# A change to a kernel

A Trainium2 kernel in Tile. Each change is traced through the code before it is run; then its result is given, and at the end why.

## The reference

~~~python
import jax
import jax.numpy as jnp
from jax import lax
import numpy as np
D_MODEL = 2048
BATCH = 1
SEQ = 512
DEPTH = 1
GRID_W = 64
N_MIXERS = 2
N_NA_LAYERS = (DEPTH + N_MIXERS - 1) // N_MIXERS
N_MLA_LAYERS = DEPTH // N_MIXERS
RMS_EPS = 1e-6
NA_HEADS = 16
NA_HEAD_DIM = 128
NA_WIDTH = NA_HEADS * NA_HEAD_DIM
NA_KH_MAX = 8
NA_KW = 16
MLA_HEADS = 16
Q_LORA_RANK = 512
KV_LORA_RANK = 512
QK_NOPE_DIM = 128
QK_ROPE_DIM = 64
QK_HEAD_DIM = QK_NOPE_DIM + QK_ROPE_DIM
V_HEAD_DIM = 128
MLA_WIDTH = MLA_HEADS * V_HEAD_DIM
MLA_IN_DIM = Q_LORA_RANK + KV_LORA_RANK + QK_ROPE_DIM + MLA_WIDTH
ROPE_THETA = 10000.0
Q_BLOCK = 128
kernel_name = "hybrid_na_mla_sandwich_encoder"
def rms_norm(x, g):
    xf = x.astype(jnp.float32)
    y = xf * lax.rsqrt(jnp.mean(xf * xf, axis=-1, keepdims=True) + RMS_EPS)
    return (y * g.astype(jnp.float32)).astype(x.dtype)
def rope_tables(length):
    inv_freq = 1.0 / (ROPE_THETA ** (jnp.arange(0, QK_ROPE_DIM, 2, dtype=jnp.float32) / QK_ROPE_DIM))
    ang = jnp.arange(length, dtype=jnp.float32)[:, None] * inv_freq[None, :]
    return jnp.cos(ang), jnp.sin(ang)
def apply_rope(x, cos, sin):
    xf = x.astype(jnp.float32)
    x1, x2 = xf[..., 0::2], xf[..., 1::2]
    c, s = cos[None, :, None, :], sin[None, :, None, :]
    out = jnp.stack([x1 * c - x2 * s, x1 * s + x2 * c], axis=-1)
    return out.reshape(x.shape).astype(x.dtype)
def neighbourhood_attention(q, k, v, rpb):
    B, L, H, Dh = q.shape
    rows = L // GRID_W
    kh = min(NA_KH_MAX, rows)
    kw = NA_KW
    qg = q.reshape(B, rows, GRID_W, H, Dh)
    kg = k.reshape(B, rows, GRID_W, H, Dh)
    vg = v.reshape(B, rows, GRID_W, H, Dh)
    col = jnp.arange(GRID_W)
    col_start = jnp.clip(col - kw // 2, 0, GRID_W - kw)
    col_idx = col_start[:, None] + jnp.arange(kw)[None, :]
    dc = col_idx - col[:, None] + (kw - 1)
    scale = Dh ** -0.5
    def one_row(r):
        row_start = jnp.clip(r - kh // 2, 0, rows - kh)
        k_rows = lax.dynamic_slice_in_dim(kg, row_start, kh, axis=1)
        v_rows = lax.dynamic_slice_in_dim(vg, row_start, kh, axis=1)
        k_nb = jnp.take(k_rows, col_idx, axis=2)
        v_nb = jnp.take(v_rows, col_idx, axis=2)
        q_r = lax.dynamic_index_in_dim(qg, r, axis=1, keepdims=False)
        s = jnp.einsum('bqhd,bxqyhd->bhqxy', q_r, k_nb).astype(jnp.float32) * scale
        dr = row_start + jnp.arange(kh) - r + (NA_KH_MAX - 1)
        bias = rpb[:, dr[None, :, None], dc[:, None, :]]
        s = s + bias[None].astype(jnp.float32)
        p = jax.nn.softmax(s.reshape(B, H, GRID_W, kh * kw), axis=-1)
        p = p.reshape(B, H, GRID_W, kh, kw).astype(v.dtype)
        return jnp.einsum('bhqxy,bxqyhd->bqhd', p, v_nb)
    out = lax.map(one_row, jnp.arange(rows))
    return jnp.transpose(out, (1, 0, 2, 3, 4)).reshape(B, L, H * Dh)
def dense_attention(q, k, v, scale):
    B, L, H, Dq = q.shape
    Dv = v.shape[-1]
    nb = L // Q_BLOCK
    qb = jnp.transpose(q.reshape(B, nb, Q_BLOCK, H, Dq), (1, 0, 2, 3, 4))
    def one_block(qi):
        s = jnp.einsum('bqhd,bkhd->bhqk', qi, k).astype(jnp.float32) * scale
        p = jax.nn.softmax(s, axis=-1).astype(v.dtype)
        return jnp.einsum('bhqk,bkhd->bqhd', p, v)
    o = lax.map(one_block, qb)
    return jnp.transpose(o, (1, 0, 2, 3, 4)).reshape(B, L, H * Dv)
def na_mixer(h, w_in, rpb):
    B, L, _ = h.shape
    q, k, v, z = jnp.split(h @ w_in, 4, axis=-1)
    shp = (B, L, NA_HEADS, NA_HEAD_DIM)
    o = neighbourhood_attention(q.reshape(shp), k.reshape(shp), v.reshape(shp), rpb)
    return o, z
def mla_mixer(h, w_in, q_norm, w_q_b, kv_norm, w_kv_b):
    B, L, _ = h.shape
    splits = [Q_LORA_RANK, Q_LORA_RANK + KV_LORA_RANK, Q_LORA_RANK + KV_LORA_RANK + QK_ROPE_DIM]
    c_q, c_kv, k_rope, z = jnp.split(h @ w_in, splits, axis=-1)
    q = (rms_norm(c_q, q_norm) @ w_q_b).reshape(B, L, MLA_HEADS, QK_HEAD_DIM)
    kv = (rms_norm(c_kv, kv_norm) @ w_kv_b).reshape(B, L, MLA_HEADS, QK_NOPE_DIM + V_HEAD_DIM)
    cos, sin = rope_tables(L)
    q = jnp.concatenate([q[..., :QK_NOPE_DIM], apply_rope(q[..., QK_NOPE_DIM:], cos, sin)], axis=-1)
    k_r = apply_rope(k_rope[:, :, None, :], cos, sin)
    k = jnp.concatenate([kv[..., :QK_NOPE_DIM],
                         jnp.broadcast_to(k_r, (B, L, MLA_HEADS, QK_ROPE_DIM))], axis=-1)
    v = kv[..., QK_NOPE_DIM:]
    o = dense_attention(q, k, v, QK_HEAD_DIM ** -0.5)
    return o, z
def setup_inputs(seed: int = 0) -> dict:
    key = jax.random.key(seed)
    ks = jax.random.split(key, 13)
    def w(k, shape, fan_in):
        return jax.random.normal(k, shape, jnp.float32) * fan_in ** -0.5
    def gain(k, shape):
        return 1.0 + 0.05 * jax.random.normal(k, shape, jnp.float32)
    return {
        "x": jax.random.normal(ks[0], (BATCH, SEQ, D_MODEL), jnp.float32),
        "norm_pre": gain(ks[1], (DEPTH, D_MODEL)),
        "norm_post": gain(ks[2], (DEPTH, D_MODEL)),
        "na_w_in": w(ks[3], (N_NA_LAYERS, D_MODEL, 4 * NA_WIDTH), D_MODEL),
        "na_rpb": 0.1 * jax.random.normal(ks[4], (N_NA_LAYERS, NA_HEADS, 2 * NA_KH_MAX - 1, 2 * NA_KW - 1), jnp.float32),
        "na_w_out": w(ks[5], (N_NA_LAYERS, NA_WIDTH, D_MODEL), NA_WIDTH),
        "mla_w_in": w(ks[6], (N_MLA_LAYERS, D_MODEL, MLA_IN_DIM), D_MODEL),
        "mla_q_norm": gain(ks[7], (N_MLA_LAYERS, Q_LORA_RANK)),
        "mla_w_q_b": w(ks[8], (N_MLA_LAYERS, Q_LORA_RANK, MLA_HEADS * QK_HEAD_DIM), Q_LORA_RANK),
        "mla_kv_norm": gain(ks[9], (N_MLA_LAYERS, KV_LORA_RANK)),
        "mla_w_kv_b": w(ks[10], (N_MLA_LAYERS, KV_LORA_RANK, MLA_HEADS * (QK_NOPE_DIM + V_HEAD_DIM)), KV_LORA_RANK),
        "mla_w_out": w(ks[11], (N_MLA_LAYERS, MLA_WIDTH, D_MODEL), MLA_WIDTH),
    }
def reference(x, norm_pre, norm_post, na_w_in, na_rpb, na_w_out, mla_w_in, mla_q_norm,
              mla_w_q_b, mla_kv_norm, mla_w_kv_b, mla_w_out):
    for i in range(DEPTH):
        h = rms_norm(x, norm_pre[i])
        j = i // N_MIXERS
        if i % N_MIXERS == 0:
            o, z = na_mixer(h, na_w_in[j], na_rpb[j])
            w_out = na_w_out[j]
        else:
            o, z = mla_mixer(h, mla_w_in[j], mla_q_norm[j], mla_w_q_b[j], mla_kv_norm[j], mla_w_kv_b[j])
            w_out = mla_w_out[j]
        y = (o * jax.nn.silu(z)) @ w_out
        x = x + rms_norm(y, norm_post[i])
    return x
_drawn_inputs = setup_inputs
def setup_inputs(seed=0):
    import zlib
    import numpy as np
    out = dict(_drawn_inputs(seed))
    spreads = {}
    factors = {}
    for name, (base, spread) in spreads.items():
        noise = np.random.default_rng([zlib.crc32(name.encode()), seed]).standard_normal(out[name].shape)
        drawn = base * np.exp(spread * noise) if base else spread * noise
        out[name] = jnp.asarray(drawn.astype(out[name].dtype))
    for name, factor in factors.items():
        out[name] = (out[name] * factor).astype(out[name].dtype)
    return out
~~~

## The kernel

This version passes the check below.

~~~python
from contextlib import ExitStack
import numpy as np
import concourse.bass as bass
import concourse.tile as tile
from concourse import mybir
from concourse._compat import with_exitstack
from concourse.masks import make_identity
F32 = mybir.dt.float32
F32R = mybir.dt.float32r
AF = mybir.ActivationFunctionType
ALU = mybir.AluOpType
P = 128
D = 2048
L = 512
GRID_W = 64
ROWS = L // GRID_W
HEADS = 16
HD = 128
KW = 16
KT = D // P
EPS = 1e-6
SCALE = HD ** -0.5
NEG = -1.0e30
CK = 2
TBL = 48
@with_exitstack
def na_block(ctx: ExitStack, tc: tile.TileContext, xT, x, gpre, gpost, w_in, w_out, rpb, mask, out):
    nc = tc.nc
    PSUM = bass.MemoryType.PSUM
    cp = ctx.enter_context(tc.tile_pool(name="cp", bufs=1))
    wp = ctx.enter_context(tc.tile_pool(name="wp", bufs=3))
    hp = ctx.enter_context(tc.tile_pool(name="hp", bufs=KT))
    ap = ctx.enter_context(tc.tile_pool(name="ap", bufs=2))
    sp = ctx.enter_context(tc.tile_pool(name="sp", bufs=2))
    pm = ctx.enter_context(tc.tile_pool(name="pm", bufs=1, space=PSUM))
    px = ctx.enter_context(tc.tile_pool(name="px", bufs=1, space=PSUM))
    def big(name, dt=F32):
        return ap.tile([P, L], dt, tag="big", name=name, bufs=15)
    gcol = cp.tile([P, KT], F32, name="gcol")
    nc.scalar.dma_start(gcol, gpre)
    ident = cp.tile([P, P], F32, name="ident")
    make_identity(nc, ident)
    ones = cp.tile([P, P], F32, name="ones")
    nc.gpsimd.memset(ones, 1.0)
    mhalf = cp.tile([P, 4], F32, name="mhalf")
    nc.gpsimd.memset(mhalf, -0.5)
    mask_sb = cp.tile([P, 3, 256], F32, name="mask_sb")
    nc.gpsimd.dma_start(mask_sb, mask)
    rstd_b = cp.tile([P, L], F32, name="rstd_b")
    edge = {}
    for par in range(2):
        edge[par, 0] = cp.tile([P, 256], F32, name=f"p0_{par}")
        nc.gpsimd.memset(edge[par, 0][:, 0:64], 0.0)
        edge[par, 3] = cp.tile([P, 256], F32, name=f"p3_{par}")
        nc.gpsimd.memset(edge[par, 3][:, 192:256], 0.0)
    def load_bias(h):
        raw = sp.tile([P, 7 * TBL + 32], F32, tag="braw", name=f"braw{h}")
        src = bass.AP(rpb.tensor, rpb.offset + h * 15 * TBL, [[1, 16], [TBL, 8], [1, 7 * TBL + 32]])
        nc.gpsimd.dma_start(raw, src)
        bm = sp.tile([P, 3, 256], F32, tag="bm", name=f"bm{h}")
        rev = bass.AP(raw.tensor, raw.offset + 7 * TBL + 31, [raw.ap[0], [-1, 32], [-TBL, 8]])
        for i in range(3):
            nc.vector.tensor_tensor(
                bm[:, i, :].rearrange("p (a b) -> p a b", b=8),
                rev,
                mask_sb[:, i, :].rearrange("p (a b) -> p a b", b=8),
                ALU.add,
            )
        return bm
    def load_w(src, n, name):
        raw = wp.tile([P, CK, L], F32, tag="raw", name=f"raw_{name}")
        nc.sync.dma_start(raw[:, :n, :], src)
        return raw
    def split_w(raw, n, name):
        hi = wp.tile([P, CK, L], F32R, tag="hi", name=f"hi_{name}")
        lo = wp.tile([P, CK, L], F32R, tag="lo", name=f"lo_{name}")
        nc.scalar.copy(hi[:, :n, :], raw[:, :n, :])
        nc.vector.tensor_tensor(lo[:, :n, :], raw[:, :n, :], hi[:, :n, :].bitcast(F32), ALU.subtract)
        return hi, lo
    def split(src, name, alloc=None):
        alloc = alloc or (lambda nm: big(nm, F32R))
        hi, lo = alloc(f"{name}h"), alloc(f"{name}l")
        nc.scalar.copy(hi, src)
        nc.vector.tensor_tensor(lo, src, hi.bitcast(F32), ALU.subtract)
        return hi, lo
    def mm3(o, a, b, start, stop):
        ah, al = a
        bh, bl = b
        nc.tensor.matmul(o, ah, bh, start=start, stop=False)
        nc.tensor.matmul(o, ah, bl, start=False, stop=False)
        nc.tensor.matmul(o, al, bh, start=False, stop=stop)
    hT = []
    acc = ap.tile([P, L], F32, tag="acc", name="acc", bufs=1)
    def take_x(raw, k0, n):
        for j in range(n):
            k = k0 + j
            hi = hp.tile([P, L], F32R, tag="hi", name=f"hth{k}")
            lo = hp.tile([P, L], F32R, tag="lo", name=f"htl{k}")
            nc.scalar.activation(hi, raw[:, j, :], AF.Copy, scale=gcol[:, k : k + 1])
            nc.vector.scalar_tensor_tensor(
                lo, raw[:, j, :], gcol[:, k : k + 1], hi.bitcast(F32), ALU.mult, ALU.subtract
            )
            hT.append((hi, lo))
    def square_x(raw, k0, n):
        for j in range(n):
            if k0 + j == 0:
                nc.scalar.activation(acc, raw[:, j, :], AF.Square)
            else:
                sq = big(f"sq{k0 + j}")
                nc.scalar.activation(sq, raw[:, j, :], AF.Square)
                nc.vector.tensor_tensor(acc, acc, sq, ALU.add)
    def finish_rstd():
        pc = px.tile([P, 4], F32, tag="T", name="pc")
        for t in range(4):
            nc.tensor.matmul(pc[:, t : t + 1], acc[:, t * P : (t + 1) * P], ones[:, 0:1], start=True, stop=True)
        ms = cp.tile([P, 4], F32, name="ms")
        nc.vector.tensor_scalar(ms, pc, 1.0 / D, EPS, ALU.mult, ALU.add)
        rc = cp.tile([P, 4], F32, name="rc")
        nc.gpsimd.tensor_tensor(rc, ms, mhalf, ALU.pow)
        dg = big("dg")
        for t in range(4):
            nc.vector.tensor_scalar(dg[:, t * P : (t + 1) * P], ident, rc[:, t : t + 1], None, ALU.mult)
        pb = px.tile([P, L], F32, tag="O", name="pb")
        nc.tensor.matmul(pb, ones, dg, start=True, stop=True)
        nc.scalar.copy(rstd_b, pb)
    g_raw = []
    def evac_q(ps, h):
        q = big(f"q{h}")
        nc.vector.scalar_tensor_tensor(q, ps, SCALE, rstd_b, ALU.mult, ALU.mult)
        return split(q, f"q{h}")
    def evac_k(ps, h):
        k = big(f"k{h}")
        nc.vector.tensor_tensor(k, ps, rstd_b, ALU.mult)
        return split(k, f"k{h}")
    def evac_v(ps, h):
        v = big(f"v{h}")
        nc.vector.tensor_tensor(v[:, 64:], ps[:, : L - 64], rstd_b[:, : L - 64], ALU.mult)
        nc.vector.tensor_tensor(v[:, :64], ps[:, L - 64 :], rstd_b[:, L - 64 :], ALU.mult)
        return v
    def evac_z(ps, h):
        z = big(f"z{h}")
        nc.vector.tensor_tensor(z, ps, rstd_b, ALU.mult)
        return z
    def gate(z, h):
        e = big(f"e{h}")
        nc.scalar.activation(e, z, AF.Exp, scale=-1.0)
        nc.vector.tensor_scalar(e, e, 1.0, None, ALU.add)
        nc.vector.reciprocal(e, e)
        nc.vector.tensor_tensor(z, z, e, ALU.mult)
    WIN = {0: (0, 64), 1: (64, 256), 2: (192, 0), 3: (256, 192)}
    VALID = {0: (64, 256), 1: (0, 256), 2: (0, 256), 3: (0, 192)}
    def scores(st):
        h = st["h"]
        qh, ql = st["q"]
        kh, kl = st["k"]
        st["s"] = {}
        for a, order in ((0, (0, 1)), (1, (3, 2))):
            s = px.tile([P, L], F32, tag="S", name=f"s{h}_{a}", bufs=2)
            for i in order:
                tok, col = WIN[i]
                mm3(
                    s[:, col : col + 256],
                    (qh[:, i * P : (i + 1) * P], ql[:, i * P : (i + 1) * P]),
                    (kh[:, tok : tok + 256], kl[:, tok : tok + 256]),
                    True,
                    True,
                )
            st["s"][a] = s
    def softmax(st):
        h, bm = st["h"], st["bm"]
        mx = sp.tile([P, 4], F32, tag="mx", name=f"mx{h}")
        sm = sp.tile([P, 4], F32, tag="sm", name=f"sm{h}")
        tt = {}
        for i in (0, 1, 3, 2):
            a = i // 2
            s = st["s"][a]
            lo, hi = VALID[i]
            base = 256 * (i % 2)
            t = sp.tile([P, 256], F32, tag="t", name=f"t{h}_{i}", bufs=4)
            nc.vector.tensor_tensor_reduce(
                out=t[:, lo:hi],
                in0=s[:, base + lo : base + hi],
                in1=bm[:, (0, 1, 1, 2)[i], lo:hi],
                op0=ALU.add,
                op1=ALU.max,
                scale=1.0,
                scalar=-3.0e38,
                accum_out=mx[:, i : i + 1],
            )
            tt[i] = t
        nm = sp.tile([P, 4], F32, tag="nm", name=f"nm{h}")
        nc.vector.tensor_scalar(nm, mx, -1.0, None, ALU.mult)
        st["p"] = {}
        for i in range(4):
            lo, hi = VALID[i]
            if i in (0, 3):
                p = edge[h % 2, i]
            else:
                p = sp.tile([P, 256], F32, tag=f"p{i}", name=f"p{h}_{i}")
            nc.scalar.activation(
                p[:, lo:hi], tt[i][:, lo:hi], AF.Exp, bias=nm[:, i : i + 1], accum_out=sm[:, i : i + 1]
            )
            st["p"][i] = p
        rs = sp.tile([P, 4], F32, tag="rs", name=f"rs{h}")
        nc.vector.reciprocal(rs, sm)
        for i in range(4):
            lo, hi = VALID[i]
            p = st["p"][i]
            nc.vector.tensor_scalar(p[:, lo:hi], p[:, lo:hi], rs[:, i : i + 1], None, ALU.mult)
    def v_tiles(st):
        h, v = st["h"], st["vT"]
        pt = px.tile([P, L], F32, tag="T", name=f"vt{h}")
        for j in range(4):
            nc.tensor.transpose(pt[:, j * P : (j + 1) * P], v[:, j * P : (j + 1) * P], ident)
        st["v"] = split(pt, f"vv{h}")
    def p_tiles(st, a):
        h, p = st["h"], st["p"]
        src = (((0, 0), (3, 1), (0, 1), (1, 0)), ((1, 1), (2, 0), (2, 1), (3, 0)))[a]
        pt = px.tile([P, L], F32, tag="T", name=f"pt{h}_{a}")
        for j, (i, half) in enumerate(src):
            nc.tensor.transpose(pt[:, j * P : (j + 1) * P], p[i][:, half * P : (half + 1) * P], ident)
        st["pt", a] = split(pt, f"pt{h}_{a}")
    def pv(st):
        h = st["h"]
        vh, vl = st["v"]
        o = px.tile([P, L], F32, tag="O", name=f"o{h}")
        first = True
        for j, a, half, dst in (
            (0, 0, 0, bass.AP(o.tensor, o.offset, [o.ap[0], [3 * P, 2], [1, P]])),
            (2, 1, 0, o[:, P : 3 * P]),
            (1, 0, 1, o[:, 0 : 2 * P]),
            (3, 1, 1, o[:, 2 * P : 4 * P]),
        ):
            ph, pl = st["pt", a]
            v = (vh[:, j * P : (j + 1) * P], vl[:, j * P : (j + 1) * P])
            m = slice(half * 256, half * 256 + 256)
            for n, (l, r) in enumerate(((v[0], ph), (v[0], pl), (v[1], ph))):
                rr = r[:, m]
                if j == 0:
                    rr = rr.rearrange("p (a b) -> p a b", b=P)
                nc.tensor.matmul(dst, l, rr, start=first, stop=(j == 3 and n == 2), skip_group_check=True)
                first = False
        g = ap.tile([P, L], F32, tag="g", name=f"g{h}", bufs=HEADS)
        nc.vector.tensor_tensor(g, o, st["z"], ALU.mult)
        g_raw.append(g)
    state = None
    hooks = {
        0: lambda st: (v_tiles(st), scores(st), softmax(st), gate(st["z"], st["h"])),
        3: lambda st: p_tiles(st, 0),
        4: lambda st: p_tiles(st, 1),
        6: pv,
    }
    for h in range(HEADS):
        if h == 0:
            plan = [1, 1] + [CK] * ((KT - 2) // CK)
        else:
            plan = [CK] * (KT // CK)
        banks = [pm.tile([P, L], F32, tag=f"u{u}", name=f"u{u}_{h}") for u in range(4)]
        st = {"h": h}
        k0 = 0
        xs = []
        for c, n in enumerate(plan):
            if h == 0:
                xr = wp.tile([P, CK, L], F32, tag="raw", name=f"xr{c}")
                nc.sync.dma_start(xr[:, :n, :], xT[k0 : k0 + n].rearrange("k p t -> p k t"))
                take_x(xr, k0, n)
            raw = load_w(w_in[h, k0 : k0 + n].rearrange("k p c -> p k c"), n, f"{h}_{c}")
            if c == 2:
                st["bm"] = load_bias(h)
            hi, lo = split_w(raw, n, f"{h}_{c}")
            if h == 0:
                square_x(xr, k0, n)
            for u in range(4):
                cs = slice(u * P, (u + 1) * P)
                for j in range(n):
                    k = k0 + j
                    mm3(banks[u], (hi[:, j, cs], lo[:, j, cs]), hT[k], k == 0, k == KT - 1)
            k0 += n
            if state is not None and c in hooks:
                hooks[c](state)
        if h == 0:
            finish_rstd()
        st["q"] = evac_q(banks[0], h)
        st["k"] = evac_k(banks[1], h)
        st["vT"] = evac_v(banks[2], h)
        st["z"] = evac_z(banks[3], h)
        state = st
    g_split = []
    def split_g(h):
        g_split.append(
            split(
                g_raw[h],
                f"g{h}",
                lambda nm: hp.tile([P, L], F32R, tag="hi" if nm.endswith("h") else "lo", name=f"s{nm}"),
            )
        )
    for h in range(HEADS - 1):
        split_g(h)
    ss = [cp.tile([P, 4], F32, name=f"ss{t}") for t in range(4)]
    yg = {}
    gp = []
    out_v = out.rearrange("(r c) d -> c r d", c=GRID_W)
    x_v = x.rearrange("(r c) d -> c r d", c=GRID_W)
    xres = {}
    for n in range(4):
        banks = [pm.tile([P, L], F32, tag=f"u{t}", name=f"y{t}_{n}") for t in range(4)]
        ns = slice(n * L, (n + 1) * L)
        gb = big(f"gpost{n}")
        nc.gpsimd.dma_start(gb, gpost[ns].partition_broadcast(P))
        for c in range(KT // CK):
            k0 = c * CK
            raw = load_w(w_out[k0 * P : (k0 + CK) * P, ns].rearrange("(k p) c -> p k c", p=P), CK, f"o{n}_{c}")
            hi, lo = split_w(raw, CK, f"o{n}_{c}")
            if n == 0 and c == 7:
                split_g(HEADS - 1)
            for t in range(4):
                ts = slice(t * P, (t + 1) * P)
                for j in range(CK):
                    k = k0 + j
                    gh, gl = g_split[k]
                    mm3(banks[t], (gh[:, ts], gl[:, ts]), (hi[:, j, :], lo[:, j, :]), k == 0, k == KT - 1)
            if n == 0 and c in hooks:
                hooks[c](state)
        for t in range(4):
            sq = big(f"ysq{n}_{t}")
            nc.scalar.activation(sq, banks[t], AF.Square, accum_out=ss[t][:, n : n + 1])
            y = ap.tile([P, L], F32, tag="g", name=f"yg{n}_{t}", bufs=HEADS)
            nc.vector.tensor_tensor(y, banks[t], gb, ALU.mult)
            yg[n, t] = y
    for t in range(4):
        tot = cp.tile([P, 1], F32, name=f"tot{t}")
        nc.vector.reduce_sum(tot, ss[t], axis=mybir.AxisListType.X)
        ms = cp.tile([P, 1], F32, name=f"yms{t}")
        nc.vector.tensor_scalar(ms, tot, 1.0 / D, EPS, ALU.mult, ALU.add)
        rc = cp.tile([P, 1], F32, name=f"yrc{t}")
        nc.gpsimd.tensor_tensor(rc, ms, mhalf[:, 0:1], ALU.pow)
        for n in range(4):
            ns = slice(n * L, (n + 1) * L)
            xr = big(f"xres{t}_{n}")
            nc.sync.dma_start(xr, x_v[16 * t : 16 * t + 16, :, ns])
            nc.vector.scalar_tensor_tensor(xr, yg[n, t], rc, xr, ALU.mult, ALU.add)
            nc.sync.dma_start(out_v[16 * t : 16 * t + 16, :, ns], xr)
def _mask():
    m = np.full((P, 3, GRID_W // 2, ROWS), NEG, np.float32)
    for typ, i in ((0, 0), (1, 1), (2, 3)):
        for c in range(16):
            col = 16 * i + c
            lo = min(max(col - KW // 2, 0), GRID_W - KW)
            for kc in range(32):
                key = 16 * i - 8 + kc
                if lo <= key < lo + KW and 0 <= key < GRID_W:
                    m[c * ROWS : (c + 1) * ROWS, typ, kc, :] = 0.0
    return np.ascontiguousarray(m.reshape(P, 3, 256))
def kernel(x, norm_pre, norm_post, na_w_in, na_rpb, na_w_out, **unused):
    import concourse.bacc as bacc
    from concourse.bass_utils import run_bass_kernel_spmd
    x2 = np.asarray(x).reshape(L, D)
    xT = x2.reshape(ROWS, GRID_W, KT, P).transpose(2, 3, 1, 0).reshape(KT, P, L)
    gpre = np.asarray(norm_pre)[0].reshape(KT, P).T
    w_in = np.asarray(na_w_in)[0].reshape(KT, P, 4, HEADS, HD).transpose(3, 0, 1, 2, 4).reshape(HEADS, KT, P, 4 * HD)
    rpb = np.pad(np.asarray(na_rpb)[0][:, ::-1, ::-1], ((0, 0), (0, 0), (8, TBL - 39)))
    feeds = {
        "xT": xT,
        "x": x2,
        "gpre": gpre,
        "gpost": np.asarray(norm_post)[0],
        "w_in": w_in,
        "w_out": np.asarray(na_w_out)[0],
        "rpb": rpb,
        "mask": _mask(),
    }
    feeds = {k: np.ascontiguousarray(v) for k, v in feeds.items()}
    nc = bacc.Bacc("TRN2", target_bir_lowering=False, num_devices=1)
    aps = {k: nc.dram_tensor(f"in_{k}", v.shape, mybir.dt.from_np(v.dtype), kind="ExternalInput").ap() for k, v in feeds.items()}
    out = nc.dram_tensor("out", (L, D), F32, kind="ExternalOutput").ap()
    with tile.TileContext(nc) as tc:
        na_block(tc, *(aps[k] for k in ("xT", "x", "gpre", "gpost", "w_in", "w_out", "rpb", "mask")), out)
    r = run_bass_kernel_spmd(nc, [{f"in_{k}": v for k, v in feeds.items()}], core_ids=[0])
    return r.results[0]["out"].reshape(1, L, D)
~~~

## The check

Each version is built for the chip and then run in the instruction-level simulator with its race detector on. The run must end, and the outputs must be finite and agree with the reference within bounds. A version can fail by a data race, a semaphore race, a deadlock, NaN or inf, wrong values, a read of memory that it has not written, or a refusal by the build. The simulator fills memory that was never written with NaN and refuses most reads of bytes that still belong to an earlier tile. Tile gives a tile its slot at its first write; tiles of one tag take their slots in the order in which the code first writes them, while other ready work may be reordered; a deadlock over slots is found when the kernel is built.

## Change 1, to the kernel above

~~~diff
--- before.py
+++ after.py
@@ -23,6 +23,15 @@
 NEG = -1.0e30
 CK = 2
 TBL = 48
+NBIG = 26
+WARM = 12
+SHIFT = P // 2
+STEPS = (
+    (("q", 0), ("k", 0), ("z", 0), ("q", 1)),
+    None,
+    (("k", 1), ("z", 1), ("q", 2), ("k", 2)),
+    (("z", 2), ("q", 3), ("k", 3), ("z", 3)),
+)
 @with_exitstack
 def na_block(ctx: ExitStack, tc: tile.TileContext, xT, x, gpre, gpost, w_in, w_out, rpb, mask, out):
     nc = tc.nc
@@ -35,26 +44,17 @@
     pm = ctx.enter_context(tc.tile_pool(name="pm", bufs=1, space=PSUM))
     px = ctx.enter_context(tc.tile_pool(name="px", bufs=1, space=PSUM))
     def big(name, dt=F32):
-        return ap.tile([P, L], dt, tag="big", name=name, bufs=15)
+        return ap.tile([P, L], dt, tag="big", name=name, bufs=NBIG)
+    nc.scalar.preload_act_table_set("exp_and_others")
+    ones = cp.tile([P, P], F32, name="ones")
+    nc.vector.memset(ones, 1.0)
     gcol = cp.tile([P, KT], F32, name="gcol")
-    nc.scalar.dma_start(gcol, gpre)
-    ident = cp.tile([P, P], F32, name="ident")
-    make_identity(nc, ident)
-    ones = cp.tile([P, P], F32, name="ones")
-    nc.gpsimd.memset(ones, 1.0)
-    mhalf = cp.tile([P, 4], F32, name="mhalf")
-    nc.gpsimd.memset(mhalf, -0.5)
-    mask_sb = cp.tile([P, 3, 256], F32, name="mask_sb")
-    nc.gpsimd.dma_start(mask_sb, mask)
-    rstd_b = cp.tile([P, L], F32, name="rstd_b")
-    edge = {}
-    for par in range(2):
-        edge[par, 0] = cp.tile([P, 256], F32, name=f"p0_{par}")
-        nc.gpsimd.memset(edge[par, 0][:, 0:64], 0.0)
-        edge[par, 3] = cp.tile([P, 256], F32, name=f"p3_{par}")
-        nc.gpsimd.memset(edge[par, 3][:, 192:256], 0.0)
+    nc.gpsimd.dma_start(gcol, gpre)
+    warm = px.tile([P, P], F32, tag="T", name="warm")
+    for i in range(WARM):
+        nc.tensor.matmul(warm, ones, ones, start=True, stop=True)
     def load_bias(h):
-        raw = sp.tile([P, 7 * TBL + 32], F32, tag="braw", name=f"braw{h}")
+        raw = sp.tile([P, 7 * TBL + 32], F32, tag="braw", name=f"braw{h}", bufs=1)
         src = bass.AP(rpb.tensor, rpb.offset + h * 15 * TBL, [[1, 16], [TBL, 8], [1, 7 * TBL + 32]])
         nc.gpsimd.dma_start(raw, src)
         bm = sp.tile([P, 3, 256], F32, tag="bm", name=f"bm{h}")
@@ -89,59 +89,62 @@
         nc.tensor.matmul(o, ah, bh, start=start, stop=False)
         nc.tensor.matmul(o, ah, bl, start=False, stop=False)
         nc.tensor.matmul(o, al, bh, start=False, stop=stop)
-    hT = []
-    acc = ap.tile([P, L], F32, tag="acc", name="acc", bufs=1)
-    def take_x(raw, k0, n):
-        for j in range(n):
-            k = k0 + j
-            hi = hp.tile([P, L], F32R, tag="hi", name=f"hth{k}")
-            lo = hp.tile([P, L], F32R, tag="lo", name=f"htl{k}")
-            nc.scalar.activation(hi, raw[:, j, :], AF.Copy, scale=gcol[:, k : k + 1])
-            nc.vector.scalar_tensor_tensor(
-                lo, raw[:, j, :], gcol[:, k : k + 1], hi.bitcast(F32), ALU.mult, ALU.subtract
-            )
-            hT.append((hi, lo))
-    def square_x(raw, k0, n):
-        for j in range(n):
-            if k0 + j == 0:
-                nc.scalar.activation(acc, raw[:, j, :], AF.Square)
-            else:
-                sq = big(f"sq{k0 + j}")
-                nc.scalar.activation(sq, raw[:, j, :], AF.Square)
-                nc.vector.tensor_tensor(acc, acc, sq, ALU.add)
-    def finish_rstd():
+    xr, hT = {}, {}
+    def load_x(k, eng):
+        xr[k] = big(f"xr{k}")
+        eng.dma_start(xr[k], xT[k])
+    def take_x(k):
+        hi = hp.tile([P, L], F32R, tag="hi", name=f"hth{k}")
+        lo = hp.tile([P, L], F32R, tag="lo", name=f"htl{k}")
+        nc.scalar.activation(hi, xr[k], AF.Copy, scale=gcol[:, k : k + 1])
+        nc.vector.scalar_tensor_tensor(
+            lo, xr[k], gcol[:, k : k + 1], hi.bitcast(F32), ALU.mult, ALU.subtract
+        )
+        hT[k] = (hi, lo)
+    def square_x(k):
+        nc.scalar.activation(xr[k], xr[k], AF.Square)
+        if k:
+            nc.vector.tensor_tensor(xr[0], xr[0], xr[k], ALU.add)
+    rstd_b = cp.tile([P, L], F32, name="rstd_b")
+    rc = cp.tile([P, 4], F32, name="rc")
+    def rstd_columns():
+        acc = xr[0]
         pc = px.tile([P, 4], F32, tag="T", name="pc")
         for t in range(4):
             nc.tensor.matmul(pc[:, t : t + 1], acc[:, t * P : (t + 1) * P], ones[:, 0:1], start=True, stop=True)
         ms = cp.tile([P, 4], F32, name="ms")
         nc.vector.tensor_scalar(ms, pc, 1.0 / D, EPS, ALU.mult, ALU.add)
-        rc = cp.tile([P, 4], F32, name="rc")
         nc.gpsimd.tensor_tensor(rc, ms, mhalf, ALU.pow)
+    def rstd_rows():
         dg = big("dg")
         for t in range(4):
             nc.vector.tensor_scalar(dg[:, t * P : (t + 1) * P], ident, rc[:, t : t + 1], None, ALU.mult)
         pb = px.tile([P, L], F32, tag="O", name="pb")
         nc.tensor.matmul(pb, ones, dg, start=True, stop=True)
         nc.scalar.copy(rstd_b, pb)
-    g_raw = []
-    def evac_q(ps, h):
-        q = big(f"q{h}")
-        nc.vector.scalar_tensor_tensor(q, ps, SCALE, rstd_b, ALU.mult, ALU.mult)
-        return split(q, f"q{h}")
-    def evac_k(ps, h):
-        k = big(f"k{h}")
-        nc.vector.tensor_tensor(k, ps, rstd_b, ALU.mult)
-        return split(k, f"k{h}")
-    def evac_v(ps, h):
-        v = big(f"v{h}")
-        nc.vector.tensor_tensor(v[:, 64:], ps[:, : L - 64], rstd_b[:, : L - 64], ALU.mult)
-        nc.vector.tensor_tensor(v[:, :64], ps[:, L - 64 :], rstd_b[:, L - 64 :], ALU.mult)
-        return v
-    def evac_z(ps, h):
-        z = big(f"z{h}")
-        nc.vector.tensor_tensor(z, ps, rstd_b, ALU.mult)
-        return z
-    def gate(z, h):
+    q_of, k_of, z_of, bm_of, s_of, p_of, pt_of, g_of = ({} for _ in range(8))
+    v_of = {}
+    def evac(kind, ps, h):
+        t = big(f"{kind}{h}")
+        for dst, src in ((slice(0, L - SHIFT), slice(SHIFT, L)), (slice(L - SHIFT, L), slice(0, SHIFT))):
+            if kind == "q":
+                nc.vector.scalar_tensor_tensor(t[:, dst], ps[:, src], SCALE, rstd_b[:, src], ALU.mult, ALU.mult)
+            else:
+                nc.vector.tensor_tensor(t[:, dst], ps[:, src], rstd_b[:, src], ALU.mult)
+        if kind == "q":
+            q_of[h] = split(t, f"q{h}")
+        elif kind == "k":
+            k_of[h] = split(t, f"k{h}")
+        else:
+            z_of[h] = t
+    def evac_v(ps, j, grp):
+        hi, lo = big(f"v{grp}_{j}h", F32R), big(f"v{grp}_{j}l", F32R)
+        s = rc[:, j : j + 1]
+        nc.scalar.activation(hi, ps, AF.Copy, scale=s)
+        nc.vector.scalar_tensor_tensor(lo, ps, s, hi.bitcast(F32), ALU.mult, ALU.subtract)
+        v_of[grp, j] = (hi, lo)
+    def gate(h):
+        z = z_of[h]
         e = big(f"e{h}")
         nc.scalar.activation(e, z, AF.Exp, scale=-1.0)
         nc.vector.tensor_scalar(e, e, 1.0, None, ALU.add)
@@ -149,11 +152,9 @@
         nc.vector.tensor_tensor(z, z, e, ALU.mult)
     WIN = {0: (0, 64), 1: (64, 256), 2: (192, 0), 3: (256, 192)}
     VALID = {0: (64, 256), 1: (0, 256), 2: (0, 256), 3: (0, 192)}
-    def scores(st):
-        h = st["h"]
-        qh, ql = st["q"]
-        kh, kl = st["k"]
-        st["s"] = {}
+    def scores(h):
+        qh, ql = q_of[h]
+        kh, kl = k_of[h]
         for a, order in ((0, (0, 1)), (1, (3, 2))):
             s = px.tile([P, L], F32, tag="S", name=f"s{h}_{a}", bufs=2)
             for i in order:
@@ -165,21 +166,23 @@
                     True,
                     True,
                 )
-            st["s"][a] = s
-    def softmax(st):
-        h, bm = st["h"], st["bm"]
+            s_of[h, a] = s
+    def softmax(h):
+        bm = bm_of[h]
         mx = sp.tile([P, 4], F32, tag="mx", name=f"mx{h}")
         sm = sp.tile([P, 4], F32, tag="sm", name=f"sm{h}")
-        tt = {}
+        nm = sp.tile([P, 4], F32, tag="nm", name=f"nm{h}")
+        rs = sp.tile([P, 4], F32, tag="rs", name=f"rs{h}")
         for i in (0, 1, 3, 2):
-            a = i // 2
-            s = st["s"][a]
             lo, hi = VALID[i]
             base = 256 * (i % 2)
-            t = sp.tile([P, 256], F32, tag="t", name=f"t{h}_{i}", bufs=4)
+            if i in (0, 3):
+                p = edge[i]
+            else:
+                p = sp.tile([P, 256], F32, tag=f"p{i}", name=f"p{h}_{i}")
             nc.vector.tensor_tensor_reduce(
-                out=t[:, lo:hi],
-                in0=s[:, base + lo : base + hi],
+                out=p[:, lo:hi],
+                in0=s_of[h, i // 2][:, base + lo : base + hi],
                 in1=bm[:, (0, 1, 1, 2)[i], lo:hi],
                 op0=ALU.add,
                 op1=ALU.max,
@@ -187,42 +190,27 @@
                 scalar=-3.0e38,
                 accum_out=mx[:, i : i + 1],
             )
-            tt[i] = t
-        nm = sp.tile([P, 4], F32, tag="nm", name=f"nm{h}")
+            p_of[h, i] = p
         nc.vector.tensor_scalar(nm, mx, -1.0, None, ALU.mult)
-        st["p"] = {}
-        for i in range(4):
+        for i in (0, 1, 3, 2):
             lo, hi = VALID[i]
-            if i in (0, 3):
-                p = edge[h % 2, i]
-            else:
-                p = sp.tile([P, 256], F32, tag=f"p{i}", name=f"p{h}_{i}")
+            p = p_of[h, i]
             nc.scalar.activation(
-                p[:, lo:hi], tt[i][:, lo:hi], AF.Exp, bias=nm[:, i : i + 1], accum_out=sm[:, i : i + 1]
+                p[:, lo:hi], p[:, lo:hi], AF.Exp, bias=nm[:, i : i + 1], accum_out=sm[:, i : i + 1]
             )
-            st["p"][i] = p
-        rs = sp.tile([P, 4], F32, tag="rs", name=f"rs{h}")
         nc.vector.reciprocal(rs, sm)
-        for i in range(4):
+        for i in (0, 1, 3, 2):
             lo, hi = VALID[i]
-            p = st["p"][i]
+            p = p_of[h, i]
             nc.vector.tensor_scalar(p[:, lo:hi], p[:, lo:hi], rs[:, i : i + 1], None, ALU.mult)
-    def v_tiles(st):
-        h, v = st["h"], st["vT"]
-        pt = px.tile([P, L], F32, tag="T", name=f"vt{h}")
-        for j in range(4):
-            nc.tensor.transpose(pt[:, j * P : (j + 1) * P], v[:, j * P : (j + 1) * P], ident)
-        st["v"] = split(pt, f"vv{h}")
-    def p_tiles(st, a):
-        h, p = st["h"], st["p"]
+    def p_tiles(h, a):
         src = (((0, 0), (3, 1), (0, 1), (1, 0)), ((1, 1), (2, 0), (2, 1), (3, 0)))[a]
         pt = px.tile([P, L], F32, tag="T", name=f"pt{h}_{a}")
         for j, (i, half) in enumerate(src):
-            nc.tensor.transpose(pt[:, j * P : (j + 1) * P], p[i][:, half * P : (half + 1) * P], ident)
-        st["pt", a] = split(pt, f"pt{h}_{a}")
-    def pv(st):
-        h = st["h"]
-        vh, vl = st["v"]
+            p = p_of[h, i]
+            nc.tensor.transpose(pt[:, j * P : (j + 1) * P], p[:, half * P : (half + 1) * P], ident)
+        pt_of[h, a] = split(pt, f"pt{h}_{a}")
+    def pv(h):
         o = px.tile([P, L], F32, tag="O", name=f"o{h}")
         first = True
         for j, a, half, dst in (
@@ -231,115 +219,163 @@
             (1, 0, 1, o[:, 0 : 2 * P]),
             (3, 1, 1, o[:, 2 * P : 4 * P]),
         ):
-            ph, pl = st["pt", a]
-            v = (vh[:, j * P : (j + 1) * P], vl[:, j * P : (j + 1) * P])
+            ph, pl = pt_of[h, a]
+            vh, vl = (t[:, (h % 4) * P : (h % 4 + 1) * P] for t in v_of[h // 4, j])
             m = slice(half * 256, half * 256 + 256)
-            for n, (l, r) in enumerate(((v[0], ph), (v[0], pl), (v[1], ph))):
+            for n, (l, r) in enumerate(((vh, ph), (vh, pl), (vl, ph))):
                 rr = r[:, m]
                 if j == 0:
                     rr = rr.rearrange("p (a b) -> p a b", b=P)
                 nc.tensor.matmul(dst, l, rr, start=first, stop=(j == 3 and n == 2), skip_group_check=True)
                 first = False
         g = ap.tile([P, L], F32, tag="g", name=f"g{h}", bufs=HEADS)
-        nc.vector.tensor_tensor(g, o, st["z"], ALU.mult)
-        g_raw.append(g)
-    state = None
-    hooks = {
-        0: lambda st: (v_tiles(st), scores(st), softmax(st), gate(st["z"], st["h"])),
-        3: lambda st: p_tiles(st, 0),
-        4: lambda st: p_tiles(st, 1),
-        6: pv,
-    }
+        nc.vector.tensor_tensor(g, o, z_of[h], ALU.mult)
+        g_of[h] = g
+    def attend(h):
+        return (
+            lambda: (scores(h), softmax(h)),
+            lambda: gate(h),
+            lambda: p_tiles(h, 0),
+            lambda: p_tiles(h, 1),
+            lambda: pv(h),
+        )
+    NCH = KT // CK
+    beside = {}
     for h in range(HEADS):
-        if h == 0:
-            plan = [1, 1] + [CK] * ((KT - 2) // CK)
-        else:
-            plan = [CK] * (KT // CK)
-        banks = [pm.tile([P, L], F32, tag=f"u{u}", name=f"u{u}_{h}") for u in range(4)]
-        st = {"h": h}
+        step = min(4 * (h // 4) + 2 + h % 4, 16)
+        at = (-4, 0, -2, -1, 0) if h == HEADS - 2 else (0, 0, 2, 3, 4)
+        for c, f in zip(at, attend(h)):
+            beside.setdefault(NCH * step + c, []).append(f)
+    for h, c in ((HEADS - 2, 2), (HEADS - 1, 5)):
+        beside.setdefault(NCH * 16 + c, []).append(lambda h=h: split_g(h))
+    def run_beside(at):
+        for f in beside.get(at, ()):
+            f()
+    load_x(0, nc.scalar)
+    ident = cp.tile([P, P], F32, name="ident")
+    make_identity(nc, ident)
+    mhalf = cp.tile([P, 4], F32, name="mhalf")
+    nc.gpsimd.memset(mhalf, -0.5)
+    mask_sb = cp.tile([P, 3, 256], F32, name="mask_sb")
+    nc.gpsimd.dma_start(mask_sb, mask)
+    edge = {}
+    for i, zero in ((0, slice(0, 64)), (3, slice(192, 256))):
+        edge[i] = cp.tile([P, 256], F32, name=f"edge{i}")
+        nc.gpsimd.memset(edge[i][:, zero], 0.0)
+    ahead = 1
+    for step in range(16):
+        grp = step // 4
+        units = STEPS[step % 4]
+        h0 = 4 * grp
+        plan = [1, 1] + [CK] * ((KT - 2) // CK) if step == 0 else [CK] * (KT // CK)
+        banks = [pm.tile([P, L], F32, tag=f"u{u}", name=f"u{u}_{step}") for u in range(4)]
         k0 = 0
-        xs = []
         for c, n in enumerate(plan):
-            if h == 0:
-                xr = wp.tile([P, CK, L], F32, tag="raw", name=f"xr{c}")
-                nc.sync.dma_start(xr[:, :n, :], xT[k0 : k0 + n].rearrange("k p t -> p k t"))
-                take_x(xr, k0, n)
-            raw = load_w(w_in[h, k0 : k0 + n].rearrange("k p c -> p k c"), n, f"{h}_{c}")
+            raw = load_w(w_in[step, k0 : k0 + n].rearrange("k p c -> p k c"), n, f"{step}_{c}")
+            if step == 0:
+                while ahead < min(KT, 2 * (k0 + n)):
+                    load_x(ahead, nc.sync)
+                    ahead += 1
+                for k in range(k0, k0 + n):
+                    take_x(k)
+            hi, lo = split_w(raw, n, f"{step}_{c}")
+            if step == 0:
+                for k in range(k0, k0 + n):
+                    square_x(k)
             if c == 2:
-                st["bm"] = load_bias(h)
-            hi, lo = split_w(raw, n, f"{h}_{c}")
-            if h == 0:
-                square_x(xr, k0, n)
+                bm_of[h0 + step % 4] = load_bias(h0 + step % 4)
+            if step == 0 and c == 0:
+                for a, b in ((hi, 0), (hi, 1), (lo, 0)):
+                    for u in range(4):
+                        nc.tensor.matmul(
+                            banks[u], a[:, 0, u * P : (u + 1) * P], hT[0][b], start=a is hi and b == 0, stop=False
+                        )
+                k0 += n
+                continue
             for u in range(4):
                 cs = slice(u * P, (u + 1) * P)
                 for j in range(n):
                     k = k0 + j
-                    mm3(banks[u], (hi[:, j, cs], lo[:, j, cs]), hT[k], k == 0, k == KT - 1)
+                    if units is None:
+                        w = (hi[:, j, :], lo[:, j, :])
+                        mm3(banks[u], tuple(t[:, cs] for t in hT[k]), w, k == 0, k == KT - 1)
+                    else:
+                        mm3(banks[u], (hi[:, j, cs], lo[:, j, cs]), hT[k], k == 0, k == KT - 1)
+                if step == 0 and c == len(plan) - 1:
+                    if u == 0:
+                        rstd_columns()
+                    if u == 2:
+                        rstd_rows()
             k0 += n
-            if state is not None and c in hooks:
-                hooks[c](state)
-        if h == 0:
-            finish_rstd()
-        st["q"] = evac_q(banks[0], h)
-        st["k"] = evac_k(banks[1], h)
-        st["vT"] = evac_v(banks[2], h)
-        st["z"] = evac_z(banks[3], h)
-        state = st
-    g_split = []
+            run_beside(NCH * step + c)
+        for u in range(4):
+            if units is None:
+                evac_v(banks[u], u, grp)
+            else:
+                evac(units[u][0], banks[u], h0 + units[u][1])
+    g_split = {}
     def split_g(h):
-        g_split.append(
-            split(
-                g_raw[h],
-                f"g{h}",
-                lambda nm: hp.tile([P, L], F32R, tag="hi" if nm.endswith("h") else "lo", name=f"s{nm}"),
-            )
-        )
-    for h in range(HEADS - 1):
+        def alloc(nm):
+            return hp.tile([P, L], F32R, tag="hi" if nm.endswith("h") else "lo", name=f"s{nm}")
+        g_split[h] = split(g_of[h], f"g{h}", alloc)
+    for h in range(HEADS - 2):
         split_g(h)
-    ss = [cp.tile([P, 4], F32, name=f"ss{t}") for t in range(4)]
-    yg = {}
-    gp = []
+    part = cp.tile([P, 4, 4], F32, name="part")
+    ms3 = cp.tile([P, 4], F32, name="ms3")
+    msy = cp.tile([P, 4], F32, name="msy")
+    rcy = cp.tile([P, 4], F32, name="rcy")
     out_v = out.rearrange("(r c) d -> c r d", c=GRID_W)
     x_v = x.rearrange("(r c) d -> c r d", c=GRID_W)
-    xres = {}
+    yg, xres = {}, {}
     for n in range(4):
         banks = [pm.tile([P, L], F32, tag=f"u{t}", name=f"y{t}_{n}") for t in range(4)]
         ns = slice(n * L, (n + 1) * L)
         gb = big(f"gpost{n}")
         nc.gpsimd.dma_start(gb, gpost[ns].partition_broadcast(P))
-        for c in range(KT // CK):
-            k0 = c * CK
-            raw = load_w(w_out[k0 * P : (k0 + CK) * P, ns].rearrange("(k p) c -> p k c", p=P), CK, f"o{n}_{c}")
-            hi, lo = split_w(raw, CK, f"o{n}_{c}")
-            if n == 0 and c == 7:
-                split_g(HEADS - 1)
-            for t in range(4):
-                ts = slice(t * P, (t + 1) * P)
-                for j in range(CK):
-                    k = k0 + j
-                    gh, gl = g_split[k]
-                    mm3(banks[t], (gh[:, ts], gl[:, ts]), (hi[:, j, :], lo[:, j, :]), k == 0, k == KT - 1)
-            if n == 0 and c in hooks:
-                hooks[c](state)
-        for t in range(4):
+        ws = {}
+        def mm_out(t, c):
+            ts = slice(t * P, (t + 1) * P)
+            hi, lo = ws[c]
+            for j in range(CK):
+                k = c * CK + j
+                gh, gl = g_split[k]
+                mm3(banks[t], (gh[:, ts], gl[:, ts]), (hi[:, j, :], lo[:, j, :]), k == 0, k == KT - 1)
+        def finish_sum(t):
             sq = big(f"ysq{n}_{t}")
-            nc.scalar.activation(sq, banks[t], AF.Square, accum_out=ss[t][:, n : n + 1])
+            nc.scalar.activation(sq, banks[t], AF.Square, accum_out=part[:, t, n : n + 1])
             y = ap.tile([P, L], F32, tag="g", name=f"yg{n}_{t}", bufs=HEADS)
             nc.vector.tensor_tensor(y, banks[t], gb, ALU.mult)
             yg[n, t] = y
-    for t in range(4):
-        tot = cp.tile([P, 1], F32, name=f"tot{t}")
-        nc.vector.reduce_sum(tot, ss[t], axis=mybir.AxisListType.X)
-        ms = cp.tile([P, 1], F32, name=f"yms{t}")
-        nc.vector.tensor_scalar(ms, tot, 1.0 / D, EPS, ALU.mult, ALU.add)
-        rc = cp.tile([P, 1], F32, name=f"yrc{t}")
-        nc.gpsimd.tensor_tensor(rc, ms, mhalf[:, 0:1], ALU.pow)
-        for n in range(4):
-            ns = slice(n * L, (n + 1) * L)
-            xr = big(f"xres{t}_{n}")
-            nc.sync.dma_start(xr, x_v[16 * t : 16 * t + 16, :, ns])
-            nc.vector.scalar_tensor_tensor(xr, yg[n, t], rc, xr, ALU.mult, ALU.add)
-            nc.sync.dma_start(out_v[16 * t : 16 * t + 16, :, ns], xr)
+        tail = 3 if n == 3 else 0
+        for c in range(NCH):
+            src = w_out[c * CK * P : (c + 1) * CK * P, ns].rearrange("(k p) c -> p k c", p=P)
+            ws[c] = split_w(load_w(src, CK, f"o{n}_{c}"), CK, f"o{n}_{c}")
+            if c < NCH - tail:
+                for t in range(4):
+                    mm_out(t, c)
+            if n == 0:
+                run_beside(NCH * 16 + c)
+            if n == 2 and c % 2 == 1:
+                t = c // 2
+                for m in range(4):
+                    xres[t, m] = big(f"xres{t}_{m}")
+                    nc.sync.dma_start(xres[t, m], x_v[16 * t : 16 * t + 16, :, m * L : (m + 1) * L])
+        for t in range(4):
+            for c in range(NCH - tail, NCH):
+                mm_out(t, c)
+            finish_sum(t)
+            col = slice(t, t + 1)
+            if n == 2:
+                nc.vector.reduce_sum(ms3[:, col], part[:, t, 0:3], axis=mybir.AxisListType.X)
+                nc.vector.tensor_scalar(ms3[:, col], ms3[:, col], 1.0 / D, EPS, ALU.mult, ALU.add)
+            if n == 3:
+                nc.vector.tensor_scalar(msy[:, col], part[:, t, 3:4], 1.0 / D, ms3[:, col], ALU.mult, ALU.add)
+                nc.gpsimd.tensor_tensor(rcy[:, col], msy[:, col], mhalf[:, 0:1], ALU.pow)
+                for m in range(4):
+                    r = xres[t, m]
+                    nc.vector.scalar_tensor_tensor(r, yg[m, t], rcy[:, col], r, ALU.mult, ALU.add)
+                    eng = nc.scalar if t == 3 and m % 2 else nc.sync
+                    eng.dma_start(out_v[16 * t : 16 * t + 16, :, m * L : (m + 1) * L], r)
 def _mask():
     m = np.full((P, 3, GRID_W // 2, ROWS), NEG, np.float32)
     for typ, i in ((0, 0), (1, 1), (2, 3)):
@@ -356,8 +392,14 @@
     from concourse.bass_utils import run_bass_kernel_spmd
     x2 = np.asarray(x).reshape(L, D)
     xT = x2.reshape(ROWS, GRID_W, KT, P).transpose(2, 3, 1, 0).reshape(KT, P, L)
+    xT = np.roll(xT, SHIFT, axis=2)
     gpre = np.asarray(norm_pre)[0].reshape(KT, P).T
-    w_in = np.asarray(na_w_in)[0].reshape(KT, P, 4, HEADS, HD).transpose(3, 0, 1, 2, 4).reshape(HEADS, KT, P, 4 * HD)
+    w5 = np.asarray(na_w_in)[0].reshape(KT, P, 4, HEADS, HD)
+    w_in = []
+    for step in range(16):
+        units = STEPS[step % 4] or [("v", j) for j in range(4)]
+        w_in.append(np.concatenate([w5[:, :, "qkvz".index(a), 4 * (step // 4) + j] for a, j in units], axis=-1))
+    w_in = np.stack(w_in)
     rpb = np.pad(np.asarray(na_rpb)[0][:, ::-1, ::-1], ((0, 0), (0, 0), (8, TBL - 39)))
     feeds = {
         "xT": xT,
~~~

### Trace

1. Hunks in order.
- Constants: NBIG=26, SHIFT=64, STEPS (four units per step, or None for v).
- Setup: act-table preload, `ones` on VectorE, `gcol` load on gpsimd, 12 `warm` matmuls in tag T; `braw` bufs=1.
- x path: `acc` and the shared raw tiles go; 16 `big` tiles `xr[k]`, squared in place; `rc` is kept.
- `evac` rotates by 64; `evac_v` writes v with tokens on partitions; `v_tiles` goes.
- softmax: tag `t` goes, exp runs in place, one `edge` pair instead of two.
- The `beside` table schedules attention. Step 0 chunk 0 is reordered.
- Output: `part`/`ms3`/`msy`/`rcy`, a 3-chunk tail, early `xres`, some stores on scalar.
- Host: xT rolled, w_in regrouped.

2. SBUF, bytes per partition, 32-byte padding.
- cp: ones 512, gcol 64, rstd_b 2048, rc 32, ms 32, ident 512, mhalf 32, mask 3072, edges 2048, part 64, ms3/msy/rcy 96 = 8512.
- wp: 9×4096 = 36864. hp: 32×2048 = 65536. ap: 26×2048 + 16×2048 = 86016.
- sp: braw 1472, bm 6144, four small tags 256, p1 and p2 4096 = 11968.
- Total 208896. The Trainium skill's SBUF page gives about 208 KiB usable, 212992. It fits with about 4,000 to spare.
- PSUM: u0..u3, T, O, S×2 = 8 banks, full but legal.

3. Is x loaded before `take_x`? `load_x(0, nc.scalar)` precedes the loop. With `ahead < min(KT, 2 * (k0 + n))`: c=0 loads x1; c=1 loads x2, x3; c=2 (k0=2, n=2) loads x4..7; c=4 reaches 16. Every `take_x(k)` has k < k0+n, already loaded. `square_x` overwrites xr[k] after both reads in `take_x`; Tile tracks that write-after-read. xr[0] takes the sum over 1..15 before `rstd_columns`. Closed.

4. Names used early: `rstd_columns` uses `mhalf`, `rstd_rows` uses `ident`, `load_bias` uses `mask_sb`; all are assigned before the step loop. `split_g` is captured by lambdas with keys 130 and 133. In the loop the largest key is 8·15+7=127, so they run only in the output stage, after the `def`. Step 0 has nine chunks, so c=8 gives key 8; the smallest key in `beside` is 16. No collision.

5. Step 0 chunk 0: the pairs (hi,0), (hi,1), (lo,0) are the three products of `mm3`. `start=a is hi and b == 0` is true only for the first product on each bank, and each u has its own bank. Chunk 1 has k=1, start False. k=15 stops in the last chunk. `continue` advances k0 first. Closed.

6. Does the roll agree everywhere? Rolled position p holds token p−64 mod 512. `evac` copies ps[64:512] to t[0:448] and ps[0:64] to t[448:512], with `rstd_b[:, src]` at the same source, so q, k and z are back in plain order. The old v had `v[:, 64:]` from `ps[:, : L - 64]`, which is the same roll now left in place. On a v step `hT[k][:, cs]` is stationary, so bank u holds rolled tokens 128u..128u+127 by 512 columns for heads 4g..4g+3. `pc[:, t]` sums rolled tile t, so `rc[:, j]` scales the right partitions. `pv` takes columns `(h % 4) * P` of `v_of[h // 4, j]`: [tokens, dims], the layout the transpose used to make.

7. Host weights: each `w5[:, :, idx, head]` is (KT,P,128) and four concatenate to 512, in STEPS order; the None step gives v for j=0..3. This matches `evac(units[u][0], banks[u], h0 + units[u][1])`.

8. Is each operand there when `attend` runs? Head 4g runs at step 4g+2: q,k,z from 4g, v from 4g+1. Head 4g+1 at 4g+3: k,z from 4g+2. Head 4g+2 at 4g+4: z from 4g+3. Head 4g+3 at 4g+5. Head 14: scores at key 124 (q,k from step 14), p_tiles 126 and 127, gate and pv at 128 (z from step 15), in that list order. Head 15: scores and gate 128, p_tiles 130 and 131, pv 132. split_g(14) at 130 and split_g(15) at 133 precede c=7, where k=14,15 are read. Closed.

9. bm has two slots. `load_bias(h)` sits at step h, c=2; softmax(h−2) at step h, c=0 precedes it. For h=15, bm13 is done at key 120 and bm14 is the other slot. Closed.

10. Could one `edge` pair be overwritten early? p_tiles(h) comes at +2 and +3, the next softmax at the next step's c=0. For head 14: softmax at 124, p_tiles(13) at 122 and 123; softmax(15) at 128 follows 127. Tile orders those accesses. Columns 0:64 and 192:256 keep their memset zeros since VALID excludes them; p1 and p2 are written whole.

11. Does `big` deadlock with 26?
- Step 0: 16 xr, then dg; the xr tiles leave once summed. Left after evac: 7.
- Step 1 adds 8 v halves: 15.
- Step 2: q0,k0 go (11), four pt tiles (15), pv leaves 10; evac adds 7: 17, plus a temporary.
- Step 3: ends at 18.
- Step 4: 14, then 18, then 13; evac adds 7: 20, plus a temporary.
- Step 5: 16, then 20 with e as 21; pv(3) frees old v, leaving 7, before new v at the end.
- End of step 15: v 8, pt 4, z14, q15, k15, z15 = 18 plus a temporary.
- Output: 16 xres, gb, sq: about 18 to 20.
The peak in code order stays under 26, and slots come from a free pool, so every release precedes the write that needs it.

12. Other tags. hp: 16 hT tiles are released after step 15; `split_g` of 0..13 follows, then 14 and 15, 16 per tag. g: 16, then 16 yg after the splits. wp: the tail holds chunks 5, 6, 7, exactly three slots, and chunk 5 needs chunk 2, whose `mm_out` is earlier. No cycle.

13. Output sums: `part[:, t, 0:3]` is reduced at n=2 after columns 0..2 exist; ms3 = sum/D + EPS; msy adds column 3 /D. This equals the former mean plus EPS. Each bank takes chunks 0..4 then 5..7, with start and stop intact. xres is loaded at n=2, c=1,3,5,7 for t=0..3, before n=3 reads it. Stores from scalar are legal plain DMAs.

14. Operand legality: `evac_v` reads one PSUM tensor per instruction, with scalar and in1 in SBUF, which meets the PSUM page's rule of one PSUM tensor input. GpSimd touches only SBUF. `warm` is never read; its PSUM slot is released after its writers and its values reach nothing. `preload_act_table_set` has no printed body; nothing printed argues against it.

15. Weighing: no fault found. The riskiest new access is the rolled v read by `pv` with `rc` scaling; it is closed by `xT = np.roll(xT, SHIFT, axis=2)` together with the rotated copies in `evac`. The remaining doubts are the 4 KiB SBUF margin and the unseen preload call. The forecast is a pass.

Verdict before the run: it passes the check (chance of passing: 87 in 100).

### Result

The version passed the check.

## Why change 1 passed

A near version gave wrong values:

~~~text
output 0 (1, 512, 2048): relative error 7.843e-02 (under 2e-2 is asked for); farthest at (0, 306, 787): -0.11684155464172363 for 1.422245979309082
~~~

From that version to this one:

~~~diff
--- before.py
+++ after.py
@@ -232,11 +232,24 @@
         nc.vector.tensor_tensor(g, o, z_of[h], ALU.mult)
         g_of[h] = g
-    def attend(h, at):
-        return {
-            at[0]: lambda: (scores(h), softmax(h), gate(h)),
-            at[1]: lambda: p_tiles(h, 0),
-            at[2]: lambda: p_tiles(h, 1),
-            at[3]: lambda: pv(h),
-        }
+    def attend(h):
+        return (
+            lambda: (scores(h), softmax(h)),
+            lambda: gate(h),
+            lambda: p_tiles(h, 0),
+            lambda: p_tiles(h, 1),
+            lambda: pv(h),
+        )
+    NCH = KT // CK
+    beside = {}
+    for h in range(HEADS):
+        step = min(4 * (h // 4) + 2 + h % 4, 16)
+        at = (-4, 0, -2, -1, 0) if h == HEADS - 2 else (0, 0, 2, 3, 4)
+        for c, f in zip(at, attend(h)):
+            beside.setdefault(NCH * step + c, []).append(f)
+    for h, c in ((HEADS - 2, 2), (HEADS - 1, 5)):
+        beside.setdefault(NCH * 16 + c, []).append(lambda h=h: split_g(h))
+    def run_beside(at):
+        for f in beside.get(at, ()):
+            f()
     load_x(0, nc.scalar)
     ident = cp.tile([P, P], F32, name="ident")
@@ -255,6 +268,4 @@
         units = STEPS[step % 4]
         h0 = 4 * grp
-        beside = (h0 - 2, h0 - 1, h0, h0 + 1)[step % 4]
-        hooks = attend(beside, (0, 2, 3, 4)) if beside >= 0 else {}
         plan = [1, 1] + [CK] * ((KT - 2) // CK) if step == 0 else [CK] * (KT // CK)
         banks = [pm.tile([P, L], F32, tag=f"u{u}", name=f"u{u}_{step}") for u in range(4)]
@@ -297,6 +308,5 @@
                         rstd_rows()
             k0 += n
-            if c in hooks:
-                hooks[c]()
+            run_beside(NCH * step + c)
         for u in range(4):
             if units is None:
@@ -318,7 +328,4 @@
     x_v = x.rearrange("(r c) d -> c r d", c=GRID_W)
     yg, xres = {}, {}
-    hooks = {**attend(HEADS - 2, (0, 1, 2, 3))}
-    more = attend(HEADS - 1, (1, 3, 4, 5))
-    NCH = KT // CK
     for n in range(4):
         banks = [pm.tile([P, L], F32, tag=f"u{t}", name=f"y{t}_{n}") for t in range(4)]
@@ -348,12 +355,5 @@
                     mm_out(t, c)
             if n == 0:
-                if c in hooks:
-                    hooks[c]()
-                if c in more:
-                    more[c]()
-                if c == 3:
-                    split_g(HEADS - 2)
-                if c == 5:
-                    split_g(HEADS - 1)
+                run_beside(NCH * 16 + c)
             if n == 2 and c % 2 == 1:
                 t = c // 2
~~~

Change 1 cuts the edge tiles to a single pair: `p = edge[i]` replaces `edge[h % 2, i]`. Every head's softmax now overwrites its predecessor's probabilities of query tiles 0 and 3, so both `p_tiles` calls of head h must be written before `softmax(h + 1)`. This rule comes from the code: Tile orders the accesses as written and cannot tell a stale head from a right one.

The tightest place is heads 14 and 15. `at = (-4, 0, -2, -1, 0) if h == HEADS - 2` puts softmax(14) at key 124 and its `p_tiles` at 126 and 127. softmax(15) comes at 128, and `p_tiles(13)` finished at 123.

The near version used `attend(HEADS - 2, (0, 1, 2, 3))` with `attend(HEADS - 1, (1, 3, 4, 5))`. At c=1 `hooks[c]()` ran `p_tiles(14, 0)`, then `more[c]()` ran softmax(15). `p_tiles(14, 1)` followed at c=2, and its `(3, 0)` read `edge[3]` with head 15's probabilities.

The values are finite, ordered and wrong. Only query tile 3, grid columns 48 to 63, is damaged. The message's farthest token, 306 = 4·64 + 50, lies in column 50. It does not name the tile, so this link is likely rather than stated. The original kernel had two pairs, and its hooks also wrote both `p_tiles` calls of a head before the next head's softmax.

On a chip. No chip run of this version is shown, and a pass in the simulator leaves that open.

The trace in hindsight. The forecast was right. Step 10 decided it: it tested exactly the reuse that broke the near version, and its keys 122, 123, 124, 127 and 128 recount correctly.

Step 11 is false in "then 20 with e as 21". `gate` is written before `p_tiles`, so step 5 of the kernel holds 16 plus e, 17, and later 20 without e. The 21 does arise in step 4's last q evacuation, still under 26.

Step 15 ranked the rolled v as riskiest; the run of the near version points to the single `edge` pair.

The byte sum of 208896 and the margin of about 4,000 recount. The result settles the two doubts of step 15, the space margin and the unprinted `preload_act_table_set`, as far as the build and simulator go.

To carry over. When a change drops a double buffer, check at every point of the schedule, especially where the last iterations are packed together, that all reads of one iteration's data are written before the next iteration's overwrite; automatic ordering keeps a wrong program order too.
